# A change to a kernel

A Trainium2 kernel in Tile for eight cores. Each change is traced through the code before it is run; then its result is given, and at the end why.

## The inputs

From the reference program:

~~~python
D_MODEL = 1024
BATCH = 1
SEQ = 512
DEPTH = 1
DEC_BATCH = 1
DEC_SEQ = 1024
PAST_LEN = 128
D_RWKV = 512
RWKV_HEAD = 64
RWKV_HEADS = D_RWKV // RWKV_HEAD
W_LORA = 32
A_LORA = 32
G_LORA = 96
GN_EPS = 64e-5
C_CONV = 512
CONV_W = 31
LN_EPS = 1e-5
N_BRANCHES = 2
N_EXPERTS = 16
D_FF_EXPERT = 1024
CAPACITY_FACTOR = 2
RMS_EPS = 1e-6
RWKV_COLS = 3 * D_RWKV + 2 * W_LORA + 2 * A_LORA + G_LORA
IN_COLS = RWKV_COLS + 2 * C_CONV + N_BRANCHES * D_MODEL
kernel_name = "hybrid_rwkv7_conformer_ec_moe_encoder"
_drawn_inputs = setup_float32
def setup_float32(seed: int = 0) -> dict:
    key = jax.random.key(0)
    ks = jax.random.split(key, 32)
    L, D, E, F = DEPTH, D_MODEL, N_EXPERTS, D_FF_EXPERT
    f32 = jnp.float32
    nrm = lambda k, shape, s: jax.random.normal(k, shape, f32) * s
    return {
        "x_prompt": nrm(ks[0], (BATCH, SEQ, D), 1.0),
        "x_sample": nrm(ks[1], (DEC_BATCH, DEC_SEQ, D), 1.0),
        "norm_mix": 1.0 + nrm(ks[2], (L, D), 0.05),
        "w_in": nrm(ks[3], (L, D, IN_COLS), D ** -0.5),
        "shift_mu_prev": jax.random.uniform(ks[4], (L, RWKV_COLS), f32, 0.0, 0.5),
        "shift_mu_next": jax.random.uniform(ks[5], (L, RWKV_COLS), f32, 0.0, 0.5),
        "decay_w0": jax.random.uniform(ks[6], (L, 2, D_RWKV), f32, -5.0, -1.0),
        "decay_up": nrm(ks[7], (L, 2, W_LORA, D_RWKV), 0.1),
        "iclr_a0": nrm(ks[8], (L, 2, D_RWKV), 0.1),
        "iclr_up": nrm(ks[9], (L, 2, A_LORA, D_RWKV), 0.1),
        "gate_up": nrm(ks[10], (L, G_LORA, D_RWKV), G_LORA ** -0.5),
        "k_k": 0.85 + nrm(ks[11], (L, D_RWKV), 0.05),
        "k_a": 1.0 + nrm(ks[12], (L, D_RWKV), 0.05),
        "r_k": nrm(ks[13], (L, RWKV_HEADS, RWKV_HEAD), 0.1),
        "lnx_w": 1.0 + nrm(ks[14], (L, D_RWKV), 0.05),
        "lnx_b": nrm(ks[15], (L, D_RWKV), 0.02),
        "w_o_rwkv": nrm(ks[16], (L, D_RWKV, D), D_RWKV ** -0.5),
        "dw_kernel": nrm(ks[17], (L, CONV_W, C_CONV), CONV_W ** -0.5),
        "dw_bias": nrm(ks[18], (L, C_CONV), 0.02),
        "conv_ln_w": 1.0 + nrm(ks[19], (L, C_CONV), 0.05),
        "conv_ln_b": nrm(ks[20], (L, C_CONV), 0.02),
        "w_o_conv": nrm(ks[21], (L, C_CONV, D), C_CONV ** -0.5),
        "w_out": nrm(ks[22], (L, D, D), D ** -0.5),
        "norm_ffn": 1.0 + nrm(ks[23], (L, D), 0.05),
        "router_w": nrm(ks[24], (L, D, E), D ** -0.5),
        "router_b": nrm(ks[25], (L, E), 0.01),
        "exp_w_gate": nrm(ks[26], (L, E, D, F), D ** -0.5),
        "exp_w_up": nrm(ks[27], (L, E, D, F), D ** -0.5),
        "exp_w_down": nrm(ks[28], (L, E, F, D), F ** -0.5),
        "norm_final": 1.0 + nrm(ks[29], (D,), 0.05),
    }
def setup_float32(seed=0):
    import zlib
    import numpy as np
    out = dict(_drawn_inputs(seed))
    spreads = {}
    factors = {'decay_up': 4.592,
     'iclr_a0': 3.725,
     'k_k': 3.644,
     'k_a': 2.898,
     'lnx_w': 3.434,
     'lnx_b': 7.835,
     'dw_bias': 4.051,
     'conv_ln_b': 5.72,
     'router_b': 25.484,
     'conv_ln_w': 3.485,
     'norm_ffn': 2.703}
    for name, (base, spread) in spreads.items():
        noise = np.random.default_rng([zlib.crc32(name.encode()), seed]).standard_normal(out[name].shape)
        drawn = base * np.exp(spread * noise) if base else spread * noise
        out[name] = __import__('jax').numpy.asarray(drawn.astype(out[name].dtype))
    for name, factor in factors.items():
        out[name] = (out[name] * factor).astype(out[name].dtype)
    return out
def setup_inputs():
    return {k: jnp.asarray(v).astype(jnp.bfloat16) for k, v in setup_float32(0).items()}
~~~

## The kernel

This version passes the check below. Parts that the changes do not touch are left out, as marked.

~~~python
import numpy as np
import ml_dtypes
from concourse import mybir
import concourse.bass as bass
from concourse.kernels.custom_comms.mesh import tile_mesh_allgather_device, tile_mesh_alltoall_device
A = mybir.AluOpType
AF = mybir.ActivationFunctionType
BF = mybir.dt.bfloat16
F32 = mybir.dt.float32
HF = mybir.dt.float16
RG = [list(range(8))]
AXES = ("core_a", "core_b", "hbm")
def input_shard_spec():
    return {
        "x_prompt": (None, AXES, None),
        "x_sample": (None, AXES, None),
        "exp_w_gate": (None, AXES, None, None),
        "exp_w_up": (None, AXES, None, None),
        "exp_w_down": (None, AXES, None, None),
    }
def _dbg(tc, name, ap):
    pass
_ID, _I2, _GM, _LM, _U = 0, 128, 192, 832, 1600
_NCB = 1728
def _consts():
    p = np.arange(128)
    s = (p % 64)[:, None]
# ... lines 28 to 42 left out
    cf = np.zeros((128, 132), np.float32)
# ... lines 44 to 49 left out
def kernel(tc, ins, outs):
    nc = tc.nc
    V, S, G, PE, SY = nc.vector, nc.scalar, nc.gpsimd, nc.tensor, nc.sync
# ... lines 53 to 55 left out
    W = {k: (v[0] if k != "norm_final" else v[:]) for k, v in ins.items()}
    def bc(ap, shape):
        return ap.to_broadcast(shape)
    from contextlib import ExitStack
    with ExitStack() as es:
        cp = es.enter_context(tc.sbuf_pool(name="cp", bufs=1))
        es2 = ExitStack()
        ps = es2.enter_context(tc.psum_pool(name="ps", bufs=1))
        PSB = {"b": 3, "q": 2, "pj": 3}
        pid = SY.partition_id()
        def psum(tag="b", dt=F32):
            return ps.tile([128, 512] if dt == F32 else [128, 1024], dt, name=tag, tag=tag, bufs=PSB[tag])
        xs = cp.tile([128, 1024], BF, name="xs")
        xp = cp.tile([64, 1024], BF, name="xp")
        cf = cp.tile([128, 132], F32, name="cf")
        SY.dma_start(out=xs[:], in_=W["x_sample"])
        SY.dma_start(out=cf[:], in_=cf_d[:, :])
        SY.dma_start(out=xp[:], in_=W["x_prompt"])
        gm = cp.tile([128, 16], BF, name="gm")
        SY.dma_start(out=gm[:, 0:8], in_=W["norm_mix"].rearrange("(k p) -> p k", p=128))
        identf = cf[:, 0:128]
        sgn, nsgn = cf[:, 130:131], cf[:, 131:132]
        nh = cp.tile([128, 16], F32, name="nh")
        V.memset(nh[:], -0.5)
        ones = cp.tile([128, 128], HF, name="ones")
        V.memset(ones[:], 1.0)
        gmf = cp.tile([128, 16], F32, name="gmf")
        V.tensor_copy(gmf[:, 0:8], gm[:, 0:8])
        def rstd(ss, n, eps, P, tag):
            ms = cp.tile([128, 1], F32, name="ms_" + tag)
            V.tensor_scalar(ms[0:P], ss, 1.0 / n, eps, A.mult, A.add)
            r = cp.tile([128, 1], F32, name="rs_" + tag)
            G.tensor_tensor(r[0:P], ms[0:P], nh[0:P, 0:1], A.pow)
            return r[0:P]
        hT = {}
        for nm, xt, P in (("s", xs, 128), ("p", xp, 64)):
            junk = cp.tile([128, 1024], BF, name="junk", tag="junk")
            ss = cp.tile([128, 1], F32, name="ss" + nm)
            S.activation(junk[0:P], xt[:], AF.Square, accum_out=ss[0:P])
            r = rstd(ss[0:P], 1024, 1e-6, P, "x" + nm)
            dgf = cp.tile([128, 128], F32, name="dgf" + nm)
            dg = cp.tile([128, 2, 128], HF, name="dg" + nm)
# ... lines 98 to 100 left out
            hloc = cp.tile([128, 8, P], HF, name="hloc" + nm)
            kb = 512 // P
            for n in range(8 // kb):
                pt = psum()
                for k in range(kb):
                    for q in range(2):
                        PE.matmul(pt[:, k * P:(k + 1) * P], xt[:, (n * kb + k) * 128:(n * kb + k + 1) * 128], dg[0:P, q, 0:P], start=(q == 0), stop=(q == 1))
                V.tensor_tensor(hloc[:, n * kb:(n + 1) * kb], pt[:].rearrange("p (k t) -> p k t", k=kb), bc(gmf[:, n * kb:(n + 1) * kb].unsqueeze(2), [128, kb, P]), A.mult)
            ht = cp.tile([128, 8, 8, P], HF, name="hT" + nm, tag="wp" if P == 128 else "hTp", bufs=2 if P == 128 else 1)
            tile_mesh_allgather_device(tc, ht[:].rearrange("p r k t -> p r (k t)"), hloc[:].rearrange("p k t -> p (k t)"), "R p f -> S p R f", replica_groups=RG)
            hT[nm] = ht
        _dbg(tc, "hTs", hT["s"][:])
        w9 = cp.tile([128, 8, 1056], BF, name="w9", tag="wp", bufs=2)
        win = W["w_in"].rearrange("(k p) c -> p k c", p=128)
        h64 = pid * 64
        OFF = dict(R=0, K=128, V=256, L=320, G=448, U1=544, U2=672, GA=800, GB=928)
        SY.dma_start(out=w9[:, :, 320:544], in_=win[:, :, 1536:1760])
        SY.dma_start(out=w9[:, :, 0:64], in_=win[:, :, bass.ds(h64, 64)])
        SY.dma_start(out=w9[:, :, 128:192], in_=win[:, :, bass.ds(h64 + 512, 64)])
        SY.dma_start(out=w9[:, :, 256:320], in_=win[:, :, bass.ds(h64 + 1024, 64)])
        SY.dma_start(out=w9[:, :, 544:608], in_=win[:, :, bass.ds(h64 + 1760, 64)])
        SY.dma_start(out=w9[:, :, 672:736], in_=win[:, :, bass.ds(h64 + 1760 + 512, 64)])
        SY.dma_start(out=w9[:, :, 800:928], in_=win[:, :, bass.ds(pid * 128 + 2784, 128)])
        SY.dma_start(out=w9[:, :, 928:1056], in_=win[:, :, bass.ds(pid * 128 + 3808, 128)])
        for o in (0, 128, 544, 672):
            V.tensor_copy(w9[:, :, o + 64:o + 128], w9[:, :, o:o + 64])
        cb = cp.tile([128, _NCB], HF, name="cb")
        SY.dma_start(out=cb[:], in_=cb_d[:, :])
        ident = cb[:, _ID:_ID + 128]
        I2 = cb[:, _I2:_I2 + 64]
        vb = cp.tile([128, 24], BF, name="vb")
        V.memset(vb[:], 0.0)
        for hf in range(2):
            q = slice(hf * 64, hf * 64 + 64)
            for j, nm in enumerate(("shift_mu_prev", "shift_mu_next")):
                SY.dma_start(out=vb[q, j:6:2], in_=W[nm][0:1536].rearrange("(j h) -> h j", j=3)[bass.ds(h64, 64), :])
            SY.dma_start(out=vb[q, 10:11], in_=W["decay_w0"][hf, bass.ds(h64, 64)].unsqueeze(1))
            SY.dma_start(out=vb[q, 11:12], in_=W["iclr_a0"][hf, bass.ds(h64, 64)].unsqueeze(1))
            SY.dma_start(out=vb[q, 12:13], in_=W["k_k"][bass.ds(h64, 64)].unsqueeze(1))
            SY.dma_start(out=vb[q, 13:14], in_=W["k_a"][bass.ds(h64, 64)].unsqueeze(1))
            SY.dma_start(out=vb[q, 14:15], in_=W["r_k"][bass.ds(pid, 1), :].rearrange("a c -> c a"))
            SY.dma_start(out=vb[q, 15:16], in_=W["dw_bias"][bass.ds(h64, 64)].unsqueeze(1))
        SY.dma_start(out=vb[:, 6:7], in_=W["shift_mu_prev"][1536:1664].unsqueeze(1))
        SY.dma_start(out=vb[:, 7:8], in_=W["shift_mu_next"][1536:1664].unsqueeze(1))
        SY.dma_start(out=vb[0:96, 8:9], in_=W["shift_mu_prev"][1664:1760].unsqueeze(1))
        SY.dma_start(out=vb[0:96, 9:10], in_=W["shift_mu_next"][1664:1760].unsqueeze(1))
        vf = cp.tile([128, 36], F32, name="vf")
        V.tensor_copy(vf[:, 0:24], vb[:])
        V.tensor_tensor(vf[:, 24:29], vf[:, 0:10:2], vf[:, 1:10:2], A.add)
        V.tensor_scalar(vf[:, 24:29], vf[:, 24:29], -1.0, 1.0, A.mult, A.add)
# ... lines 151 to 153 left out
        rkb = cp.tile([128, 1], BF, name="rkb")
        V.tensor_copy(rkb[:], vb[:, 14:15])
        lup = cp.tile([128, 128], BF, name="lup")
# ... lines 157 to 160 left out
        gup = cp.tile([96, 64], BF, name="gup")
        SY.dma_start(out=gup[:], in_=W["gate_up"][:, bass.ds(h64, 64)])
        wc = cp.tile([128, 16], BF, name="wc")
        V.memset(wc[:], 0.0)
        SY.dma_start(out=wc[0:64, 0:16], in_=W["dw_kernel"][0:31:2, bass.ds(h64, 64)].rearrange("t c -> c t"))
        SY.dma_start(out=wc[64:128, 0:15], in_=W["dw_kernel"][1:31:2, bass.ds(h64, 64)].rearrange("t c -> c t"))
        wch = cp.tile([128, 16], BF, name="wch")
        V.tensor_scalar(wch[:], wc[:], 0.5, None, A.mult)
        D2 = cp.tile([128, 16, 64], BF, name="D2")
        V.tensor_tensor(D2[:], bc(I2.unsqueeze(1), [128, 16, 64]), bc(wch[:].unsqueeze(2), [128, 16, 64]), A.mult)
        lnx = cp.tile([128, 2, 64], BF, name="lnx")
        SY.dma_start(out=lnx[:, 0, :], in_=W["lnx_w"][bass.ds(h64, 64)].partition_broadcast(128))
        SY.dma_start(out=lnx[:, 1, :], in_=W["lnx_b"][bass.ds(h64, 64)].partition_broadcast(128))
        lnxh = cp.tile([128, 2, 64], BF, name="lnxh")
        V.tensor_scalar(lnxh[:], lnx[:], 0.5, None, A.mult)
        cln = cp.tile([128, 2, 512], BF, name="cln")
        SY.dma_start(out=cln[:, 0, :], in_=W["conv_ln_w"].partition_broadcast(128))
        SY.dma_start(out=cln[:, 1, :], in_=W["conv_ln_b"].partition_broadcast(128))
        nfin = cp.tile([128, 128], BF, name="nfin")
        SY.dma_start(out=nfin[:], in_=W["norm_final"][bass.ds(pid * 128, 128)].partition_broadcast(128))
        rtb = cp.tile([128, 16], BF, name="rtb")
        SY.dma_start(out=rtb[:], in_=W["router_b"].partition_broadcast(128))
        rtw = cp.tile([128, 8, 16], BF, name="rtw")
        SY.dma_start(out=rtw[:], in_=W["router_w"].rearrange("(k p) e -> p k e", p=128))
        SY.dma_start(out=gm[:, 8:16], in_=W["norm_ffn"].rearrange("(k p) -> p k", p=128))
        V.tensor_copy(gmf[:, 8:16], gm[:, 8:16])
        rtf = cp.tile([128, 8, 16], F32, name="rtf")
        V.tensor_tensor(rtf[:], rtw[:], bc(gmf[:, 8:16].unsqueeze(2), [128, 8, 16]), A.mult)
        rtg = cp.tile([128, 8, 2, 16], HF, name="rtg")
        V.tensor_copy(rtg[:, :, 0, :], rtf[:])
        V.tensor_tensor(rtg[:, :, 1, :], rtf[:], rtg[:, :, 0, :], A.subtract)
        class _Sized:
            BUFS = {"b2": 9, "b4": 4, "b6": 1, "big": 2}
            def tile(self, shape, dt, name, tag=None, bufs=None):
                n = 4 if dt == F32 else 2
                for d in shape[1:]:
                    n *= d
                for lim, tg in ((512, None), (2048, "b2"), (4096, "b4"), (6144, "b6")):
                    if n <= lim:
                        break
                else:
                    tg = tag
                if n <= 512 or tg is None:
                    return gpool.tile(shape, dt, name=name, tag=(tag or name))
                return gpool.tile(shape, dt, name=name, tag=tg, bufs=self.BUFS.get(tg, 1))
        def load_expert(nm, e, gate):
            if (nm, e) in (("down", 0), ("up", 0)):
                dst = cp.tile([128, 8, 1024], BF, name="w%s%d" % (nm, e), tag="wp", bufs=2)
            elif (nm, e) in (("gate", 0), ("down", 1)):
                dst = mpool.tile([128, 8, 1024], BF, name="w%s%d" % (nm, e), tag="w16")
            else:
                dst = tpool.tile([128, 8, 1024], BF, name="w%s%d" % (nm, e))
            for j in range(4):
                V.tensor_copy(dst[0:1, 2 * j, 0:1], gate)
            v = W["exp_w_" + nm][e].rearrange("(k p) f -> p k f", p=128)
            for j in range(4):
                SY.dma_start(out=dst[:, 2 * j:2 * j + 2], in_=v[:, 2 * j:2 * j + 2])
            return dst
        ycs = cp.tile([128, 8, 128], HF, name="ycs")
        ycp = cp.tile([64, 8, 128], HF, name="ycp")
        gts = cp.tile([128, 8, 2, 192], HF, name="gts")
        seqs = [("s", 1024, 128), ("p", 512, 64)]
        rw = es2.enter_context(tc.sbuf_pool(name="rw", bufs=1))
        cv = es2.enter_context(tc.sbuf_pool(name="cv", bufs=1))
        HB, FB = 11, 9
        def rhs(nm, k, n):
            if nm == "s":
                return hT["s"][:, 4 * n:4 * n + 4, k, :]
            return hT["p"][:, :, k, :]
        def project(nm, T, off, M, only=None):
            res = []
            for n in (range(T // 512) if only is None else (only,)):
                pt = psum("pj")
                for k in range(8):
                    PE.matmul(pt[0:M], w9[:, k, off:off + M], rhs(nm, k, n), start=(k == 0), stop=(k == 7))
                res.append(pt)
            return res
        def shifted(nm, T, off, M, ci, name, dt=HF):
            pts = project(nm, T, off, M)
            z = rw.tile([128, T], F32, name="zf" + nm, tag="f" + nm, bufs=FB)
            zo = rw.tile([128, T], HF, name=name + nm, tag="h" + nm, bufs=HB) if dt == HF else z
            for n, pt in enumerate(pts):
                S.activation(z[0:M, n * 512:n * 512 + 512], pt[0:M], AF.Copy, scale=vf[0:M, 24 + ci:25 + ci])
            for n, pt in enumerate(pts):
                a, L = n * 512, min(512, T - 1 - n * 512)
                V.scalar_tensor_tensor(z[0:M, a + 1:a + 1 + L], pt[0:M, 0:L], vf[0:M, 2 * ci:2 * ci + 1], z[0:M, a + 1:a + 1 + L], A.mult, A.add)
            for n, pt in enumerate(pts):
                a = n * 512
                b0 = 1 if n == 0 else 0
                V.scalar_tensor_tensor(zo[0:M, a + b0 - 1:a + 511], pt[0:M, b0:512], vf[0:M, 2 * ci + 1:2 * ci + 2], z[0:M, a + b0 - 1:a + 511], A.mult, A.add)
            if dt == HF:
                V.tensor_copy(zo[0:M, T - 1:T], z[0:M, T - 1:T])
            return zo
        ccb = cp.tile([128, 1], F32, name="ccb")
        V.memset(ccb[:], -0.5 * float(np.exp(-0.5)))
        hlf = cp.tile([128, 1], F32, name="hlf")
        V.memset(hlf[:], 0.5)
        sm = rw.tile([128, 1024], HF, name="sm")
        G.memset(sm[:], 1.0)
        G.memset(sm[:, 0:1024:64], 0.0)
        def rwkv(nm, T):
            NB, C = T // 128, T // 64
            NG = NB * 2
            SB = "b" if nm == "s" else "q"
            sub = {(1024,): [T], (2, 1024): [2, T], (16, 64): [C, 64], (8, 2, 128): [NB, 2, 128], (16, 320): [NG, 320], (8, 320): [NB, 320]}
            def t(shape, dt, name):
                shape = sub.get(tuple(shape), list(shape))
                n = 4 if dt == F32 else 2
                for d in shape:
                    n *= d
                if n == 2 * T:
                    return rw.tile([128] + shape, dt, name=name + nm, tag="h" + nm, bufs=HB)
                if n == 4 * T:
                    return rw.tile([128] + shape, dt, name=name + nm, tag="f" + nm, bufs=FB)
                return rw.tile([128] + shape, dt, name=name + nm)
            zl = shifted(nm, T, OFF["L"], 128, 3, "zl")
            zk = shifted(nm, T, OFF["K"], 128, 1, "zk", F32)
            zr = shifted(nm, T, OFF["R"], 128, 0, "zr", F32)
            zv = shifted(nm, T, OFF["V"], 64, 2, "zv")
            zg = shifted(nm, T, OFF["G"], 96, 4, "zg")
            if nm == "s":
                _dbg(tc, "zr", zr[:]); _dbg(tc, "zk", zk[:]); _dbg(tc, "zl", zl[:])
            tw = t([1024], HF, "tw")
            S.activation(tw[0:64, 0:T], zl[0:64, 0:T], AF.Tanh)
            th = t([1024], F32, "th")
            ta = t([1024], HF, "ta")
            for n in range(T // 512):
                c = slice(n * 512, n * 512 + 512)
                p1 = psum(SB)
                PE.matmul(p1[:], lup[0:64, :], tw[0:64, c], start=True, stop=True)
                S.activation(th[:, c], p1[:], AF.Tanh, scale=0.5, bias=vf[:, 30:31])
                p2 = psum(SB)
                PE.matmul(p2[:], lup[64:128, :], zl[64:128, c], start=True, stop=True)
                S.activation(ta[:, c], p2[:], AF.Tanh, scale=0.5, bias=vf[:, 31:32])
            cc = -0.5 * float(np.exp(-0.5))
            d1 = t([1024], F32, "d1")
# ... lines 297 to 317 left out
            DI = t([16, 64], HF, "DI")
# ... lines 319 to 336 left out
            AR = t([2, 1024], F32, "AR")
# ... lines 338 to 362 left out
            TP = 128 if nm == "s" else 64
# ... lines 364 to 381 left out
            g4 = lambda ap: ap.rearrange("p (b d) t -> p b d t", d=2)
            def lmask(l, dd):
                m = cb[:, _LM:_LM + 768].rearrange("p (d l t) -> p d l t", d=2, l=6)[:, :, l, :]
                return m
# ... lines 386 to 393 left out
            for l in range(1, 6):
# ... lines 395 to 399 left out
                for gb in range(NG // 8):
# ... lines 401 to 414 left out
                    if l < 5:
                        S.copy(Tn[:, gs, :], p2[:].rearrange("p (g t) -> p g t", t=64))
                    S.copy(TTn[:, gs, :], p3[:].rearrange("p (g t) -> p g t", t=64))
                Tm, TT = Tn, TTn
            if nm == "s":
                _dbg(tc, "TT", TT[:])
            X = t([8, 2, 128], HF, "X")
            tok = t([8, 320], HF, "tok")
            for b in range(NB):
                pt, pf = psum(SB, HF), psum(SB)
                tk = slice(b * 128, b * 128 + 128)
                PE.transpose(pt[:, 0:64], zv[0:64, tk], ident[0:64, 0:64])
                PE.transpose(pt[:, 128:256], Bh[:, tk], ident)
                PE.transpose(pt[:, 256:384], Kh[:, tk], ident)
                PE.transpose(pf[:, 0:128], AR[:, 0, tk], identf)
                S.copy(tok[:, b, 0:256], pt[:, 128:384])
                S.copy(tok[:, b, 256:320], pt[:, 0:64])
                S.activation(X[:, b, :, 0:64], pf[:, 0:128].rearrange("p (d c) -> p d c", d=2), AF.Copy, scale=-1.0)
            for b in range(NB):
                pa = psum(SB)
                for d in range(2):
                    for q in range(2):
                        r = slice(q * 64, q * 64 + 64)
                        PE.matmul(pa[r, d * 64:d * 64 + 64], Gs[r, 2 * b + d, 128:192], tok[r, b, 256:320], start=True, stop=True)
                V.tensor_copy(X[:, b, :, 64:128], pa[:, 0:128].rearrange("p (d c) -> p d c", d=2))
            WU = t([8, 2, 128], HF, "WU")
# ... lines 441 to 449 left out
            MT = t([16, 64], HF, "MT")
            PT = t([1024], HF, "PT")
            DN = t([16, 64], F32, "DN")
# ... lines 453 to 523 left out
            V.tensor_reduce(vr[0:TP], Qs, mybir.AxisListType.X, A.add)
            V.tensor_scalar(vr[0:TP], vr[0:TP], 1.0 / 64, 64e-5, A.mult, A.add)
            rs = t([8], F32, "rsg")
            G.tensor_tensor(rs[0:TP], vr[0:TP], nh[0:TP, 0:8], A.pow)
            V.tensor_tensor(Yt, Yt, bc(rs[0:TP].unsqueeze(2), [TP, 8, 64]), A.mult)
            V.tensor_tensor(Yt, Yt, bc(lnxh[0:TP, 0:1, :], [TP, 8, 64]), A.mult)
            V.tensor_tensor(Yt, Yt, bc(lnxh[0:TP, 1:2, :], [TP, 8, 64]), A.add)
            bv = t([8, 64], F32, "bv")
            if nm == "s":
                vt = tok[:, 0:8, 256:320]
            else:
                pt = psum(SB, HF)
                for r in range(8):
                    PE.transpose(pt[0:64, r * 64:r * 64 + 64], zv[0:64, r * 64:r * 64 + 64], ident[0:64, 0:64])
                vtt = t([8, 64], HF, "vtt")
                S.copy(vtt[0:64], pt[0:64, 0:512].rearrange("p (r c) -> p r c", c=64))
                vt = vtt[0:64]
            V.tensor_tensor(bv[0:TP], vt, bc(bon[0:TP].unsqueeze(2), [TP, 8, 64]), A.mult)
            V.tensor_tensor(Yt, Yt, bv[0:TP], A.add)
            tg = t([1024], HF, "tg")
            S.activation(tg[0:96, 0:T], zg[0:96, 0:T], AF.Tanh, scale=0.5)
            V.tensor_scalar(tg[0:96, 0:T], tg[0:96, 0:T], 1.0, None, A.add)
            pg = psum(SB)
            for b in range(8):
                PE.matmul(pg[0:TP, b * 64:b * 64 + 64], tg[0:96, b * TP:b * TP + TP], gup[:], start=True, stop=True)
            dst = (ycs if nm == "s" else ycp)[:, :, 0:64]
            V.tensor_tensor(dst, Yt, pg[0:TP].rearrange("p (b c) -> p b c", c=64), A.mult)
        def conv(nm, T):
            TP = T // 8
            c2 = cv.tile([128, T + 32], HF, name="c2" + nm)
            G.memset(c2[:], 0.0)
            for n in range(T // 512):
                u2 = project(nm, T, OFF["U2"], 128, n)[0]
                th = cv.tile([128, 512], HF, name="cth", tag="cth", bufs=2)
                S.activation(th[:], u2[:], AF.Tanh, scale=0.5)
                u1 = project(nm, T, OFF["U1"], 128, n)[0]
                V.scalar_tensor_tensor(c2[0:64, 15 + n * 512:15 + n * 512 + 512], th[0:64], 1.0, u1[0:64], A.add, A.mult)
                V.scalar_tensor_tensor(c2[64:128, 14 + n * 512:14 + n * 512 + 512], th[64:128], 1.0, u1[64:128], A.add, A.mult)
            co = cv.tile([128, T], HF, name="co" + nm)
            for n in range(T // 512):
                pc = psum("pj")
                for i in range(16):
                    PE.matmul(pc[0:64], D2[:, i, :], c2[:, n * 512 + 2 * i:n * 512 + 2 * i + 512], start=(i == 0), stop=(i == 15))
                S.activation(co[0:64, n * 512:n * 512 + 512], pc[0:64], AF.Identity, bias=vf[0:64, 15:16])
            pt = psum("b", HF)
            for r in range(8):
                PE.transpose(pt[0:TP, r * 64:r * 64 + 64], co[0:64, r * TP:r * TP + TP], ident[0:64, 0:64])
            S.copy((ycs if nm == "s" else ycp)[:, :, 64:128], pt[0:TP, 0:512].rearrange("p (r c) -> p r c", c=64))
        def gates(nm, T):
            TP = T // 8
            o = 0 if nm == "s" else 128
            for j, off in enumerate((OFF["GA"], OFF["GB"])):
                for n in range(T // 512):
                    pt = project(nm, T, off, 128, n)[0]
                    nr = 512 // TP
                    S.activation(gts[:, n * nr:(n + 1) * nr, j, o:o + TP], pt[:].rearrange("p (r t) -> p r t", t=TP), AF.Tanh, scale=0.5)
        for nm, T, _ in seqs:
            rwkv(nm, T)
        for nm, T, _ in seqs:
            conv(nm, T)
            gates(nm, T)
        woab = cp.tile([128, 8, 1024], BF, name="woab", tag="wp", bufs=2)
        woa, wob = woab[:, 0:4], woab[:, 4:8]
        SY.dma_start(out=woa, in_=W["w_o_rwkv"].rearrange("(k p) d -> p k d", p=128))
        SY.dma_start(out=wob, in_=W["w_o_conv"].rearrange("(k p) d -> p k d", p=128))
        wout = cp.tile([128, 8, 1024], BF, name="wout", tag="wp", bufs=2)
# ... lines 590 to 593 left out
        PSB = {"b": 8}
# ... lines 595 to 597 left out
        mp = rp = _Sized()
        rcs = rp.tile([128, 8, 128], HF, name="rcs")
        rcp = rp.tile([64, 8, 128], HF, name="rcp")
        grc = rp.tile([128, 8, 2, 192], HF, name="grc")
# ... lines 602 to 605 left out
        wts = [[load_expert(k, 0, rcp[0:1, 0, 0:1]) for k in ("gate", "up", "down")]]
        yT = mp.tile([128, 4, 192], HF, name="yT")
        sT = mp.tile([128, 4, 192], HF, name="sT")
        pya, pyb = psum("b", HF), psum("b", HF)
        for nm, rc, P, o in (("s", rcs, 128, 0), ("p", rcp, 64, 128)):
            st = mp.tile([128, 6], F32, name="bst" + nm)
            cl = mp.tile([128, 8, 64], HF, name="cl" + nm)
            V.tensor_copy(cl[0:P], rc[:, :, 64:128])
            yl = mp.tile([128, 8, 64], HF, name="yl" + nm)
# ... lines 615 to 618 left out
            mv = mp.tile([128, 2], F32, name="mv" + nm)
            V.bn_aggr(mv[0:P], st[0:P])
            r = rstd(mv[0:P, 1:2], 1, 1e-5, P, "cl" + nm)
            xn = mp.tile([128, 512], F32, name="xnc" + nm)
# ... lines 623 to 625 left out
            th = mp.tile([128, 512], F32, name="thc" + nm)
            S.activation(th[0:P], xn[0:P], AF.Tanh, scale=0.5)
            tb = mp.tile([128, 512], HF, name="tb" + nm)
# ... lines 629 to 634 left out
        mix = mp.tile([128, 8, 192], HF, name="mix")
        for m in range(8):
# ... lines 637 to 641 left out
            m1 = mp.tile([128, 192], F32, name="m1", tag="m1", bufs=2)
            m2 = mp.tile([128, 192], F32, name="m2", tag="m2", bufs=2)
# ... lines 644 to 646 left out
        x2, x2b, xnb, afs = {}, {}, {}, mp.tile([128, 8, 4], F32, name="afs")
        V.memset(afs[:], 0.0)
        xnT = mp.tile([128, 8, 192], HF, name="xnT")
        xall = {}
        for nm, xt, P, o in (("s", xs, 128, 0), ("p", xp, 64, 128)):
            x2t = mp.tile([128, 1024], F32, name="x2" + nm)
# ... lines 653 to 658 left out
            junk = mp.tile([128, 1024], BF, name="junk2", tag="junk2")
            ss = mp.tile([128, 1], F32, name="ss2" + nm)
            S.activation(junk[0:P], x2t[0:P], AF.Square, accum_out=ss[0:P])
            r = rstd(ss[0:P], 1024, 1e-6, P, "f" + nm)
            xb = mp.tile([128, 1024], HF, name="xnb" + nm)
            V.tensor_scalar(xb[0:P], x2t[0:P], r, None, A.mult)
            x2[nm], xnb[nm] = x2t, xb
            x2b[nm] = gpool.tile([128, 1024], BF, name="x2b" + nm)
# ... lines 667 to 676 left out
            lg = mp.tile([128, 16], F32, name="lg" + nm)
            V.tensor_tensor(lg[0:P], pl[0:P, 0:16], rtb[0:P], A.add)
            mx = mp.tile([128, 4], F32, name="mx" + nm)
            V.tensor_reduce(mx[0:P, 0:1], lg[0:P], mybir.AxisListType.X, A.max, negate=True)
            S.activation(lg[0:P], lg[0:P], AF.Exp, bias=mx[0:P, 0:1], accum_out=mx[0:P, 1:2])
            V.reciprocal(mx[0:P, 2:3], mx[0:P, 1:2])
            c = slice(0, 2) if nm == "s" else slice(2, 4)
            V.tensor_scalar(afs[0:P, :, c], lg[0:P].rearrange("p (r e) -> p r e", e=2), mx[0:P, 2:3], None, A.mult)
        afc = mp.tile([128, 8, 4], F32, name="afc")
        tile_mesh_alltoall_device(tc, afc[:], afs[:], replica_groups=RG)
        for nm, P in (("s", 128), ("p", 64)):
            xa = mp.tile([128, 8, 1024], HF, name="xall" + nm, tag="big")
# ... lines 689 to 691 left out
        for nm, P in (("s", 128), ("p", 64)):
            xr = mpool.tile([128, 8, 128], BF, name="x2r" + nm)
            tile_mesh_alltoall_device(tc, xr[0:P], x2b[nm][0:P].rearrange("p (r c) -> p r c", r=8), replica_groups=RG)
            x2r[nm] = xr
        selx = mpool.tile([128, 2560], HF, name="selx")
        selT = [selx[:, e * 1024:e * 1024 + 1024] for e in range(2)]
        selTp = selx[:, 2048:2560]
        gsl = mpool.tile([128, 8], F32, name="gsl")
        sels = mp.tile([128, 8, 2, 128], HF, name="sels")
        selp = mp.tile([64, 8, 128], HF, name="selp")
        Um = cb[:, _U:_U + 128]
        for nm, P, T, o in (("s", 128, 1024, 0), ("p", 64, 512, 2)):
            for e in range(2):
                rows = mp.tile([128, 1024], F32, name="rows", tag="rows", bufs=2)
# ... lines 706 to 711 left out
                tie = mp.tile([128, 8, P], HF, name="tie", tag="tie", bufs=2)
# ... lines 713 to 716 left out
                for r in range(8):
                    a = afc[0:P, r, o + e:o + e + 1]
                    mk = mp.tile([128, 1024], HF, name="mk", tag="mk", bufs=3)
# ... lines 720 to 723 left out
                    for n in range(T // 512):
                        own = n == (r * P) // 512
                        PE.matmul(pk[n][:], ones[0:P, :], mk[0:P, n * 512:n * 512 + 512], start=(r == 0), stop=(r == 7 and not own))
                        if own:
                            PE.matmul(pk[n][:, r * P - n * 512:hi - n * 512], ones[0:P, :], tie[0:P, r, 0:P], start=False, stop=(r == 7))
                for n in range(T // 512):
                    c = slice(n * 512, n * 512 + 512)
                    if nm == "s":
                        V.tensor_scalar(selT[e][:, c], pk[n][:], cf[:, 128:129], None, A.is_equal)
                    else:
                        h = slice(e * 64, e * 64 + 64)
                        V.tensor_scalar(selTp[h, c], pk[n][h], cf[h, 129:130], None, A.is_equal)
                    h = slice(0, 128) if nm == "s" else slice(e * 64, e * 64 + 64)
                    io = cf[h, 128:129] if nm == "s" else cf[h, 129:130]
                    jk = mp.tile([128, 512], HF, name="jk", tag="jk", bufs=2)
                    V.scalar_tensor_tensor(jk[h], pk[n][h], io, rows[h, c], A.is_equal, A.mult, accum_out=gsl[h, 2 * e + n:2 * e + n + 1] if nm == "s" else gsl[h, 4:5])
                if nm == "s":
                    V.tensor_tensor(gsl[:, 2 * e:2 * e + 1], gsl[:, 2 * e:2 * e + 1], gsl[:, 2 * e + 1:2 * e + 2], A.add)
                    pt = psum("b", HF)
                    for r in range(8):
                        PE.transpose(pt[:, r * 128:r * 128 + 128], selT[e][:, r * 128:r * 128 + 128], ident)
                    S.copy(sels[:, :, e, :], pt[:].rearrange("p (r s) -> p r s", s=128))
        pt = psum("b", HF)
        for r in range(8):
            PE.transpose(pt[0:64, r * 128:r * 128 + 128], selTp[:, r * 64:r * 64 + 64], ident)
        S.copy(selp[:], pt[0:64].rearrange("p (r s) -> p r s", s=128))
        _dbg(tc, "selT0", selT[0][:]); _dbg(tc, "selTp", selTp[:])
        xe = mpool.tile([128, 8, 2, 192], BF, name="xe")
        for k in range(8):
            px = psum()
            c = slice(k * 128, k * 128 + 128)
            for r in range(8):
                PE.matmul(px[:, 0:256], xall["s"][:, r, c], sels[:, r].rearrange("p e s -> p (e s)"), start=(r == 0), stop=(r == 7))
            for r in range(8):
                PE.matmul(px[:, 256:384], xall["p"][0:64, r, c], selp[:, r, :], start=(r == 0), stop=(r == 7))
            S.activation(xe[:, k, :, 0:128], px[:, 0:256].rearrange("p (e s) -> p e s", e=2), AF.Copy, scale=gmf[:, 8 + k:9 + k])
            V.tensor_scalar(xe[:, k, :, 128:192], px[:, 256:384].rearrange("p (e s) -> p e s", e=2), gmf[:, 8 + k:9 + k], None, A.mult)
        es3.close()
        tpool = es.enter_context(tc.sbuf_pool(name="tp", bufs=1))
        wts.append([load_expert(k, 1, xe[0:1, 7, 0, 0:1]) for k in ("gate", "up", "down")])
        selA = tpool.tile([128, 8, 2560], HF, name="selA")
        tile_mesh_allgather_device(tc, selA[:], selx[:], "R p f -> S p R f", replica_groups=RG)
        ysd = tpool.tile([128, 8, 3, 128], BF, name="ysd", tag="y6", bufs=2)
        yrc = tpool.tile([128, 8, 3, 128], BF, name="yrc", tag="y6", bufs=2)
        for e in range(2):
            hid = mpool.tile([128, 8, 192], BF, name="hid", tag="hid", bufs=2)
            for f in range(8):
                pg = psum()
                c = slice(f * 128, f * 128 + 128)
                for k in range(8):
                    PE.matmul(pg[:, 0:192], wts[e][0][:, k, c], xe[:, k, e, :], start=(k == 0), stop=(k == 7))
                for k in range(8):
                    PE.matmul(pg[:, 192:384], wts[e][1][:, k, c], xe[:, k, e, :], start=(k == 0), stop=(k == 7))
                sg = mpool.tile([128, 192], BF, name="sg", tag="sg", bufs=2)
                S.activation(sg[:], pg[:, 0:192], AF.Silu)
                V.tensor_tensor(hid[:, f, :], sg[:], pg[:, 192:384], A.mult)
            for n in range(2):
                c = slice(n * 512, n * 512 + 512)
                py = psum()
                for f in range(8):
                    PE.matmul(py[:], hid[:, f, 0:128], wts[e][2][:, f, c], start=(f == 0), stop=(f == 7))
                S.activation(ysd[:, 4 * n:4 * n + 4, e, :], py[:].rearrange("p (r c) -> p r c", c=128), AF.Copy, scale=gsl[:, 2 * e:2 * e + 1])
                h = slice(e * 64, e * 64 + 64)
                py = psum()
                for f in range(8):
                    PE.matmul(py[h], hid[:, f, 128:192], wts[e][2][:, f, c], start=(f == 0), stop=(f == 7))
                V.tensor_scalar(ysd[h, 4 * n:4 * n + 4, 2, :], py[h].rearrange("p (r c) -> p r c", c=128), gsl[h, 4:5], None, A.mult)
        tile_mesh_alltoall_device(tc, yrc[:].rearrange("p r j c -> p r (j c)"), ysd[:].rearrange("p r j c -> p r (j c)"), replica_groups=RG)
        x3 = {}
        sq3 = tpool.tile([128, 128], BF, name="sq3")
        ssq = tpool.tile([128, 16], F32, name="ssq")
        V.memset(ssq[:], 0.0)
        for nm, P in (("s", 128), ("p", 64)):
            x3t = tpool.tile([128, 8, 128], F32, name="x3" + nm, tag="y6" if nm == "s" else "x3p", bufs=2 if nm == "s" else 1)
# ... lines 798 to 811 left out
        sqa = tpool.tile([128, 8, 16], F32, name="sqa")
        tile_mesh_allgather_device(tc, sqa[:], ssq[:], "R p f -> S p R f", replica_groups=RG)
        sst = tpool.tile([128, 16], F32, name="sst")
        V.tensor_reduce(sst[:], sqa[:].rearrange("p r i -> p i r"), mybir.AxisListType.X, A.add)
        V.tensor_scalar(sst[:], sst[:], 1.0 / 1024, 1e-6, A.mult, A.add)
        rso = tpool.tile([128, 16], F32, name="rso")
        G.tensor_tensor(rso[:], sst[:], nh[:], A.pow)
        bufs = {}
# ... lines 820 to 822 left out
        for nm, P, o, i0, ni, out in (("s", 128, 0, 0, 4, outs[1]), ("s", 128, 0, 4, 4, outs[1]), ("p", 64, 8, 0, 4, outs[0]), ("p", 64, 8, 4, 4, outs[0])):
            tg = "%s%d" % (nm, i0)
            ob = tpool.tile([128, ni, 128], BF, name="ob" + tg, tag="ob", bufs=2)
# ... lines 826 to 834 left out
~~~

## The check

Each version is built for the chip and then run in the instruction-level simulator with its race detector on. The run must end, and the outputs must be finite and agree with the reference within bounds. A version can fail by a data race, a semaphore race, a deadlock, NaN or inf, wrong values, a read of memory that it has not written, or a refusal by the build. The simulator fills memory that was never written with NaN and refuses most reads of bytes that still belong to an earlier tile. Tile gives a tile its slot at its first write; tiles of one tag take their slots in the order in which the code first writes them, while other ready work may be reordered; a deadlock over slots is found when the kernel is built.

## Change 1, to the kernel above

~~~diff
--- before.py
+++ after.py
@@ -110,20 +110,16 @@
             tile_mesh_allgather_device(tc, ht[:].rearrange("p r k t -> p r (k t)"), hloc[:].rearrange("p k t -> p (k t)"), "R p f -> S p R f", replica_groups=RG)
             hT[nm] = ht
         _dbg(tc, "hTs", hT["s"][:])
-        w9 = cp.tile([128, 8, 1056], BF, name="w9", tag="wp", bufs=2)
+        w9 = cp.tile([128, 8, 800], BF, name="w9", tag="wp", bufs=2)
         win = W["w_in"].rearrange("(k p) c -> p k c", p=128)
         h64 = pid * 64
-        OFF = dict(R=0, K=128, V=256, L=320, G=448, U1=544, U2=672, GA=800, GB=928)
-        SY.dma_start(out=w9[:, :, 320:544], in_=win[:, :, 1536:1760])
-        SY.dma_start(out=w9[:, :, 0:64], in_=win[:, :, bass.ds(h64, 64)])
-        SY.dma_start(out=w9[:, :, 128:192], in_=win[:, :, bass.ds(h64 + 512, 64)])
-        SY.dma_start(out=w9[:, :, 256:320], in_=win[:, :, bass.ds(h64 + 1024, 64)])
-        SY.dma_start(out=w9[:, :, 544:608], in_=win[:, :, bass.ds(h64 + 1760, 64)])
-        SY.dma_start(out=w9[:, :, 672:736], in_=win[:, :, bass.ds(h64 + 1760 + 512, 64)])
-        SY.dma_start(out=w9[:, :, 800:928], in_=win[:, :, bass.ds(pid * 128 + 2784, 128)])
-        SY.dma_start(out=w9[:, :, 928:1056], in_=win[:, :, bass.ds(pid * 128 + 3808, 128)])
-        for o in (0, 128, 544, 672):
-            V.tensor_copy(w9[:, :, o + 64:o + 128], w9[:, :, o:o + 64])
+        OFF = dict(L=0, RK=128, U2=256, UV=320, G=448, GA=544, GB=672)
+        SY.dma_start(out=w9[:, :, 0:128], in_=win[:, :, 1536:1664])
+        for o, c in ((128, h64), (192, h64 + 512), (256, h64 + 1760 + 512), (320, h64 + 1760), (384, h64 + 1024)):
+            SY.dma_start(out=w9[:, :, o:o + 64], in_=win[:, :, bass.ds(c, 64)])
+        SY.dma_start(out=w9[:, :, 448:544], in_=win[:, :, 1664:1760])
+        SY.dma_start(out=w9[:, :, 544:672], in_=win[:, :, bass.ds(pid * 128 + 2784, 128)])
+        SY.dma_start(out=w9[:, :, 672:800], in_=win[:, :, bass.ds(pid * 128 + 3808, 128)])
         cb = cp.tile([128, _NCB], HF, name="cb")
         SY.dma_start(out=cb[:], in_=cb_d[:, :])
         ident = cb[:, _ID:_ID + 128]
@@ -133,7 +129,9 @@
         for hf in range(2):
             q = slice(hf * 64, hf * 64 + 64)
             for j, nm in enumerate(("shift_mu_prev", "shift_mu_next")):
-                SY.dma_start(out=vb[q, j:6:2], in_=W[nm][0:1536].rearrange("(j h) -> h j", j=3)[bass.ds(h64, 64), :])
+                SY.dma_start(out=vb[q, j:j + 1], in_=W[nm][bass.ds(h64 + 512 * hf, 64)].unsqueeze(1))
+                if hf:
+                    SY.dma_start(out=vb[q, 2 + j:3 + j], in_=W[nm][bass.ds(h64 + 1024, 64)].unsqueeze(1))
             SY.dma_start(out=vb[q, 10:11], in_=W["decay_w0"][hf, bass.ds(h64, 64)].unsqueeze(1))
             SY.dma_start(out=vb[q, 11:12], in_=W["iclr_a0"][hf, bass.ds(h64, 64)].unsqueeze(1))
             SY.dma_start(out=vb[q, 12:13], in_=W["k_k"][bass.ds(h64, 64)].unsqueeze(1))
@@ -235,22 +233,41 @@
                     PE.matmul(pt[0:M], w9[:, k, off:off + M], rhs(nm, k, n), start=(k == 0), stop=(k == 7))
                 res.append(pt)
             return res
-        def shifted(nm, T, off, M, ci, name, dt=HF):
-            pts = project(nm, T, off, M)
+        def shift(nm, T, pts, rows, ci, name, dt=HF):
+            q = rows
             z = rw.tile([128, T], F32, name="zf" + nm, tag="f" + nm, bufs=FB)
             zo = rw.tile([128, T], HF, name=name + nm, tag="h" + nm, bufs=HB) if dt == HF else z
             for n, pt in enumerate(pts):
-                S.activation(z[0:M, n * 512:n * 512 + 512], pt[0:M], AF.Copy, scale=vf[0:M, 24 + ci:25 + ci])
+                S.activation(z[q, n * 512:n * 512 + 512], pt[q], AF.Copy, scale=vf[q, 24 + ci:25 + ci])
             for n, pt in enumerate(pts):
                 a, L = n * 512, min(512, T - 1 - n * 512)
-                V.scalar_tensor_tensor(z[0:M, a + 1:a + 1 + L], pt[0:M, 0:L], vf[0:M, 2 * ci:2 * ci + 1], z[0:M, a + 1:a + 1 + L], A.mult, A.add)
+                V.scalar_tensor_tensor(z[q, a + 1:a + 1 + L], pt[q, 0:L], vf[q, 2 * ci:2 * ci + 1], z[q, a + 1:a + 1 + L], A.mult, A.add)
             for n, pt in enumerate(pts):
                 a = n * 512
                 b0 = 1 if n == 0 else 0
-                V.scalar_tensor_tensor(zo[0:M, a + b0 - 1:a + 511], pt[0:M, b0:512], vf[0:M, 2 * ci + 1:2 * ci + 2], z[0:M, a + b0 - 1:a + 511], A.mult, A.add)
+                V.scalar_tensor_tensor(zo[q, a + b0 - 1:a + 511], pt[q, b0:512], vf[q, 2 * ci + 1:2 * ci + 2], z[q, a + b0 - 1:a + 511], A.mult, A.add)
             if dt == HF:
-                V.tensor_copy(zo[0:M, T - 1:T], z[0:M, T - 1:T])
+                V.tensor_copy(zo[q, T - 1:T], z[q, T - 1:T])
             return zo
+        def shifted(nm, T, off, M, ci, name, dt=HF):
+            return shift(nm, T, project(nm, T, off, M), slice(0, M), ci, name, dt)
+        lo, hi = slice(0, 64), slice(64, 128)
+        c2s = {}
+        def conv_in(nm, T):
+            c2 = cv.tile([128, T + 32], HF, name="c2" + nm)
+            G.memset(c2[:], 0.0)
+            uvs = []
+            for n in range(T // 512):
+                u2 = project(nm, T, OFF["U2"], 64, n)[0]
+                th = cv.tile([128, 512], HF, name="cth", tag="cth", bufs=2)
+                S.activation(th[lo], u2[lo], AF.Tanh, scale=0.5)
+                uv = project(nm, T, OFF["UV"], 128, n)[0]
+                V.scalar_tensor_tensor(c2[lo, 15 + n * 512:15 + n * 512 + 512], th[lo], 1.0, uv[lo], A.add, A.mult)
+                uvs.append(uv)
+            zv = shift(nm, T, uvs, hi, 1, "zv")
+            SY.dma_start(out=c2[hi, 0:T + 31], in_=c2[lo, 1:T + 32])
+            c2s[nm] = c2
+            return zv
         ccb = cp.tile([128, 1], F32, name="ccb")
         V.memset(ccb[:], -0.5 * float(np.exp(-0.5)))
         hlf = cp.tile([128, 1], F32, name="hlf")
@@ -274,12 +291,16 @@
                     return rw.tile([128] + shape, dt, name=name + nm, tag="f" + nm, bufs=FB)
                 return rw.tile([128] + shape, dt, name=name + nm)
             zl = shifted(nm, T, OFF["L"], 128, 3, "zl")
-            zk = shifted(nm, T, OFF["K"], 128, 1, "zk", F32)
-            zr = shifted(nm, T, OFF["R"], 128, 0, "zr", F32)
-            zv = shifted(nm, T, OFF["V"], 64, 2, "zv")
+            zrk = shifted(nm, T, OFF["RK"], 128, 0, "zrk", F32)
+            zr, zk = t([1024], F32, "zr"), t([1024], F32, "zk")
+            for q in (lo, hi):
+                SY.dma_start(out=zk[q, 0:T], in_=zrk[hi, 0:T])
+            for q in (lo, hi):
+                SY.dma_start(out=zr[q, 0:T], in_=zrk[lo, 0:T])
+            zv = conv_in(nm, T)
             zg = shifted(nm, T, OFF["G"], 96, 4, "zg")
             if nm == "s":
-                _dbg(tc, "zr", zr[:]); _dbg(tc, "zk", zk[:]); _dbg(tc, "zl", zl[:])
+                pass
             tw = t([1024], HF, "tw")
             S.activation(tw[0:64, 0:T], zl[0:64, 0:T], AF.Tanh)
             th = t([1024], F32, "th")
@@ -423,7 +444,7 @@
             for b in range(NB):
                 pt, pf = psum(SB, HF), psum(SB)
                 tk = slice(b * 128, b * 128 + 128)
-                PE.transpose(pt[:, 0:64], zv[0:64, tk], ident[0:64, 0:64])
+                PE.transpose(pt[:, 0:64], zv[64:128, tk], ident[64:128, 64:128])
                 PE.transpose(pt[:, 128:256], Bh[:, tk], ident)
                 PE.transpose(pt[:, 256:384], Kh[:, tk], ident)
                 PE.transpose(pf[:, 0:128], AR[:, 0, tk], identf)
@@ -534,7 +555,7 @@
             else:
                 pt = psum(SB, HF)
                 for r in range(8):
-                    PE.transpose(pt[0:64, r * 64:r * 64 + 64], zv[0:64, r * 64:r * 64 + 64], ident[0:64, 0:64])
+                    PE.transpose(pt[0:64, r * 64:r * 64 + 64], zv[64:128, r * 64:r * 64 + 64], ident[64:128, 64:128])
                 vtt = t([8, 64], HF, "vtt")
                 S.copy(vtt[0:64], pt[0:64, 0:512].rearrange("p (r c) -> p r c", c=64))
                 vt = vtt[0:64]
@@ -550,24 +571,18 @@
             V.tensor_tensor(dst, Yt, pg[0:TP].rearrange("p (b c) -> p b c", c=64), A.mult)
         def conv(nm, T):
             TP = T // 8
-            c2 = cv.tile([128, T + 32], HF, name="c2" + nm)
-            G.memset(c2[:], 0.0)
-            for n in range(T // 512):
-                u2 = project(nm, T, OFF["U2"], 128, n)[0]
-                th = cv.tile([128, 512], HF, name="cth", tag="cth", bufs=2)
-                S.activation(th[:], u2[:], AF.Tanh, scale=0.5)
-                u1 = project(nm, T, OFF["U1"], 128, n)[0]
-                V.scalar_tensor_tensor(c2[0:64, 15 + n * 512:15 + n * 512 + 512], th[0:64], 1.0, u1[0:64], A.add, A.mult)
-                V.scalar_tensor_tensor(c2[64:128, 14 + n * 512:14 + n * 512 + 512], th[64:128], 1.0, u1[64:128], A.add, A.mult)
-            co = cv.tile([128, T], HF, name="co" + nm)
-            for n in range(T // 512):
-                pc = psum("pj")
-                for i in range(16):
-                    PE.matmul(pc[0:64], D2[:, i, :], c2[:, n * 512 + 2 * i:n * 512 + 2 * i + 512], start=(i == 0), stop=(i == 15))
-                S.activation(co[0:64, n * 512:n * 512 + 512], pc[0:64], AF.Identity, bias=vf[0:64, 15:16])
+            c2, H2 = c2s[nm], T // 2
+            co = cv.tile([128, H2], HF, name="co" + nm)
+            pc = psum("pj")
+            for i in range(16):
+                for q in range(2):
+                    r = slice(q * 64, q * 64 + 64)
+                    PE.matmul(pc[r, 0:H2], D2[:, i, :], c2[:, q * H2 + 2 * i:q * H2 + 2 * i + H2], start=(i == 0), stop=(i == 15))
+            S.activation(co[:], pc[:, 0:H2], AF.Identity, bias=vf[:, 15:16])
             pt = psum("b", HF)
             for r in range(8):
-                PE.transpose(pt[0:TP, r * 64:r * 64 + 64], co[0:64, r * TP:r * TP + TP], ident[0:64, 0:64])
+                q = slice((r // 4) * 64, (r // 4) * 64 + 64)
+                PE.transpose(pt[0:TP, r * 64:r * 64 + 64], co[q, (r % 4) * TP:(r % 4) * TP + TP], ident[q, q])
             S.copy((ycs if nm == "s" else ycp)[:, :, 64:128], pt[0:TP, 0:512].rearrange("p (r c) -> p r c", c=64))
         def gates(nm, T):
             TP = T // 8
@@ -684,6 +699,8 @@
             V.tensor_scalar(afs[0:P, :, c], lg[0:P].rearrange("p (r e) -> p r e", e=2), mx[0:P, 2:3], None, A.mult)
         afc = mp.tile([128, 8, 4], F32, name="afc")
         tile_mesh_alltoall_device(tc, afc[:], afs[:], replica_groups=RG)
+        afh = mp.tile([128, 8, 4], HF, name="afh")
+        V.tensor_copy(afh[:], afc[:])
         for nm, P in (("s", 128), ("p", 64)):
             xa = mp.tile([128, 8, 1024], HF, name="xall" + nm, tag="big")
             tile_mesh_allgather_device(tc, xa[0:P], xnb[nm][0:P], "R p f -> S p R f", replica_groups=RG)
@@ -733,12 +750,7 @@
                     else:
                         h = slice(e * 64, e * 64 + 64)
                         V.tensor_scalar(selTp[h, c], pk[n][h], cf[h, 129:130], None, A.is_equal)
-                    h = slice(0, 128) if nm == "s" else slice(e * 64, e * 64 + 64)
-                    io = cf[h, 128:129] if nm == "s" else cf[h, 129:130]
-                    jk = mp.tile([128, 512], HF, name="jk", tag="jk", bufs=2)
-                    V.scalar_tensor_tensor(jk[h], pk[n][h], io, rows[h, c], A.is_equal, A.mult, accum_out=gsl[h, 2 * e + n:2 * e + n + 1] if nm == "s" else gsl[h, 4:5])
                 if nm == "s":
-                    V.tensor_tensor(gsl[:, 2 * e:2 * e + 1], gsl[:, 2 * e:2 * e + 1], gsl[:, 2 * e + 1:2 * e + 2], A.add)
                     pt = psum("b", HF)
                     for r in range(8):
                         PE.transpose(pt[:, r * 128:r * 128 + 128], selT[e][:, r * 128:r * 128 + 128], ident)
@@ -747,6 +759,16 @@
         for r in range(8):
             PE.transpose(pt[0:64, r * 128:r * 128 + 128], selTp[:, r * 64:r * 64 + 64], ident)
         S.copy(selp[:], pt[0:64].rearrange("p (r s) -> p r s", s=128))
+        pgs = psum()
+        for e in range(2):
+            for r in range(8):
+                PE.matmul(pgs[:, e:e + 1], sels[:, r, e, :], afh[:, r, e:e + 1], start=(r == 0), stop=(r == 7))
+        pgp = psum()
+        for r in range(8):
+            PE.matmul(pgp[:, 0:2], selp[:, r, :], afh[0:64, r, 2:4], start=(r == 0), stop=(r == 7))
+        V.tensor_copy(gsl[:, 0:2], pgs[:, 0:2])
+        V.tensor_copy(gsl[0:64, 4:5], pgp[0:64, 0:1])
+        V.tensor_copy(gsl[64:128, 4:5], pgp[64:128, 1:2])
         _dbg(tc, "selT0", selT[0][:]); _dbg(tc, "selTp", selTp[:])
         xe = mpool.tile([128, 8, 2, 192], BF, name="xe")
         for k in range(8):
@@ -762,6 +784,7 @@
         tpool = es.enter_context(tc.sbuf_pool(name="tp", bufs=1))
         wts.append([load_expert(k, 1, xe[0:1, 7, 0, 0:1]) for k in ("gate", "up", "down")])
         selA = tpool.tile([128, 8, 2560], HF, name="selA")
+        V.tensor_copy(selA[0:1, 0, 0:1], wts[1][1][0:1, 7, 0:1])
         tile_mesh_allgather_device(tc, selA[:], selx[:], "R p f -> S p R f", replica_groups=RG)
         ysd = tpool.tile([128, 8, 3, 128], BF, name="ysd", tag="y6", bufs=2)
         yrc = tpool.tile([128, 8, 3, 128], BF, name="yrc", tag="y6", bufs=2)
@@ -782,7 +805,7 @@
                 py = psum()
                 for f in range(8):
                     PE.matmul(py[:], hid[:, f, 0:128], wts[e][2][:, f, c], start=(f == 0), stop=(f == 7))
-                S.activation(ysd[:, 4 * n:4 * n + 4, e, :], py[:].rearrange("p (r c) -> p r c", c=128), AF.Copy, scale=gsl[:, 2 * e:2 * e + 1])
+                S.activation(ysd[:, 4 * n:4 * n + 4, e, :], py[:].rearrange("p (r c) -> p r c", c=128), AF.Copy, scale=gsl[:, e:e + 1])
                 h = slice(e * 64, e * 64 + 64)
                 py = psum()
                 for f in range(8):
~~~

### Trace

1. Hunks in order.
 - w9 shrinks to 800 columns per k, with a new OFF map and new column loads. The duplicating `V.tensor_copy` loop goes.
 - vb columns 0..3 hold R|K in the two halves and V in the high half.
 - `shift` takes a row slice; `conv_in` is new (pj banks, c2, cth, an SBUF-to-SBUF DMA).
 - rwkv: zrk is projected once, and zr and zk are filled by DMA. zv now lives on partitions 64..127.
 - Two transposes read `zv[64:128]`.
 - conv: pc holds two halves, co is [128, T/2], and the transposes read rows `q`.
 - afh is new. gsl now comes from matmuls instead of the jk accumulation. A gating copy goes into selA. The gsl index becomes `e`.

2. w9 columns. L is 0:128 from 1536. RK is 128:256, with h64 (R) at 128 and h64+512 (K) at 192. U2 is at 256 from h64+2272. UV puts h64+1760 at 320 and h64+1024 (V) at 384. G is 448:544 from 1664:1760, GA 544:672, GB 672:800. All 800 columns are written, and every offset in OFF falls where it is loaded. The tag "wp" also holds 16384-byte tiles, so 12800 bytes fit.

3. vb. For hf=0, `vb[q, j:j + 1]` takes mu at h64 (R, low rows). For hf=1 it takes h64+512 (K, high rows), and columns 2 and 3 take h64+1024 (V, high rows). `V.memset(vb[:], 0.0)` covers the rest. The sum `vf[:, 0:10:2]` plus `vf[:, 1:10:2]` gives column 24 for RK and 25 for V. ci=0 with 128 rows and ci=1 with hi therefore read the right scales. ci=3 and ci=4 are untouched.

4. `shift` with hi: z, pt, zo and vf all start at partition 64. `scalar_tensor_tensor` has one PSUM tensor and one SBUF tensor, so the operands are legal. First trip n=0: a=0, L=512, writes 1..512 after both Copy passes. n=1: L=511, writes 513..1023. The last column is copied by `zo[q, T - 1:T]`. Closed.

5. Could pj (3 banks) deadlock in conv_in? For s the order is u2_0, uv_0, u2_1, uv_1. uv_0 stays live, u2_1 takes the third bank, and uv_1 takes u2_0's bank, which is freed by its Tanh. u2_0's release depends only on that activation, so there is no cycle. For p there is one trip.

6. Tag "f" (9 slots): zl's z, zrk, zk, zr, zv's z and zg's z are six first writes where there were five. Every tile from zk onward, and all later ones, moves by one place. The distances among them stay the same; only short-lived zrk is inserted. No deadlock follows. The h tag count is unchanged.

7. zk and zr: `out=zk[q, 0:T], in_=zrk[hi, 0:T]` for both q fills 128 rows; likewise zr from lo. This gives the old duplicated layout, F32 to F32, with plain DMA and tracked dependencies.

8. c2: the old high half held u at 14+t, the low half at 15+t, so hi[x]=lo[x+1]. `c2[hi, 0:T + 31]` from `c2[lo, 1:T + 32]` does that, and the memset covers column T+31. Closed by the memset and those bounds.

9. Who reads zv's low half now? The printed readers are the two transposes, both moved to 64:128 with `ident[64:128, 64:128]`, an identity block if ident is one (_consts is partly left out). Lines 297 to 523 are largely left out; whether they use zv is not seen. Names `lo` and `hi`: the later `hi - n*512` rebinding comes after every rwkv call, so the closures have already run.

10. conv matmuls: for i=0, q=0 writes `pc[0:64]` and q=1 writes `pc[64:128]`, interleaved. Does the second start clear the first group's bits? The Trainium skill (PSUM) says the zero region is the bank times the 32-partition quadrants written. Quadrants 0,1 and 2,3 are disjoint, so no. Both use all 128 rows (K=128). The last read for s, i=15, q=1, is 512+30 to 1054, within 1056. For p it is 256+30+256=542, within 544. bias vf column 15 is loaded for both halves.

11. conv transposes: `q = slice((r // 4) * 64, ...)`, then `PE.transpose(pt[0:TP, r * 64:r * 64 + 64], co[q, ...], ident[q, q])`.
 - s, r=0: operands on partitions 0..63, so K=64 in row groups 0,1; output pt[0:128, 0:64].
 - r=3: the same rows, output columns 192:256.
 - r=4: operands on 64..127, row groups 2,3; output pt[0:128, 256:320].
 - r=7: the same rows, columns 448:512.
 pt is one HF tile of 2 KiB, one bank. Every output starts at partition 0, so r=3 and r=4 write the same bank and the same quadrants from disjoint row tiles.
 Does anything order them? They are adjacent TensorE instructions with no wait between, and the only reader, `S.copy(... pt[0:TP, 0:512] ...)`, follows all eight. Queue order is issue order; the Trainium skill (TensorE) says matmuls in different row groups run concurrently, a few ns apart. The PSUM page says two TensorE writes from different row tiles of one tiling mode into one bank × quadrant raise PSUM_COLLISION. Tile gives two TensorE instructions queue order only, so it adds no wait here. The old code used `co[0:64]` for all r, a single row tile. For p the output is pt[0:64], and r=3/r=4 meet the same way.

12. Does the printed passing code already contain that pattern? `PE.matmul(pa[r, ...], Gs[r, ...], tok[r, ...])` uses two row tiles, but output rows r differ, hence different quadrants. p1 and p2 are separate tiles. `zv[64:128]` followed by `Bh[:, tk]` overlaps in row groups, since Bh takes all 128 rows. So step 11 is new, and no printed line closes it.

13. gsl: `sels[:, r, e, :]` by `afh[:, r, e:e + 1]` sums over tokens p and ranks r to [slot, 1]. The e=1 group starts after e=0 has stopped, so cleared bits do no harm. pgp uses 64 rows; columns 0 and 1 go to rows 0:64 and 64:128 of gsl column 4. afh is written whole, because afs is memset before the exchange. fp16 rounding of the gate is about 2^-11, below bf16's. Readers use `gsl[:, e:e + 1]` and column 4, both written.

14. selA gate: wts[1][1] is up of expert 1; element row 7 is written by its last DMA (6:8). The copy precedes the gather into selA, so a write-after-write edge exists. up depends on xe, not on selA, so there is no cycle. afh is 64 bytes.

15. Weighing: arithmetic, layouts, slots and bounds hold in the printed lines. The one open fault is step 11, met in conv on every core at r=3 to r=4: unordered row-tile writes to one bank and quadrant. Forecast: a PSUM bank conflict, reported as a race. The remaining doubt is whether the simulator overlaps two transposes in one queue.

Verdict before the run: it fails with a data race (chance of passing: 38 in 100).

### Result

The version failed with a data race.

~~~text
concourse.bass_interp.WorkerRaceCondition: Worker process crashed during simulation: 1 (exit code 1), 2 (exit code 1), 3 (exit code 1), 4 (exit code 1), 5 (exit code 1), 6 (exit code 1), 7 (exit code 1), 8 (exit code 1)
Worker 1 raised bass_rust.PsumBankConflict: PSUM bank conflict (core 0): PE WRITE(b_2592) and the earlier PE WRITE(b_2592) both use PSUM bank 0, partitions 0-31, and nothing orders them: the earlier instruction is PE instruction #2794 and engine PE is only synchronized with PE instructions through #2763. PSUM collision: two Tensor Engine matmuls from different row tiles (stationary operands at SBUF partitions 0 and 64, tiling mode 64x128) write the same PSUM bank quadrant (partitions 0-127 and 0-127) without ordering. The PE array runs different row tiles of one tiling mode concurrently; on tr [cut]
Prior Instruction I-2596 :  PE Matmult out=[dt.float16@b_2592_set+192:[[1024, 128], [1, 64]]] in=[dt.float16@cb_205_set:[[1728, 64], [1, 64]], dt.float16@cos_2557_set+384:[[512, 64], [1, 128]]] start_tensor_calc=True stop_tensor_calc=True is_transpose=True tile_size=(64, 128) tile_position=(0, 0) ldweights=False  layer=timed_kernel
Current Instruction I-2597 :  PE Matmult out=[dt.float16@b_2592_set+256:[[1024, 128], [1, 64]]] in=[dt.float16@cb_205_set+110656:[[1728, 64], [1, 64]], dt.float16@cos_2557_set+32768:[[512, 64], [1, 128]]] start_tensor_calc=True stop_tensor_calc=True is_transpose=True tile_size=(64, 128) tile_position=(64, 0) ldweights=False  layer=timed_kernel
Prior Instruction Traceback:
File "kernel.py", line 598, in kernel
conv(nm, T)
File "kernel.py", line 585, in conv
PE.transpose(pt[0:TP, r * 64:r * 64 + 64], co[q, (r % 4) * TP:(r % 4) * TP + TP], ident[q, q])
~~~

## Trying a fix

Step 11 of the trace found this: I-2596 is r=3 (`co` rows 0:64, `+192`), I-2597 is r=4 (rows 64:128, `+256`), both in `b_2592`, bank 0. Here each of the two row tiles gets its own PSUM tile; the two-half `co` stays, and no other printed lines share the slip.

~~~diff
--- before.py
+++ after.py
@@ -580,9 +580,10 @@
                     PE.matmul(pc[r, 0:H2], D2[:, i, :], c2[:, q * H2 + 2 * i:q * H2 + 2 * i + H2], start=(i == 0), stop=(i == 15))
             S.activation(co[:], pc[:, 0:H2], AF.Identity, bias=vf[:, 15:16])
-            pt = psum("b", HF)
+            pts = (psum("b", HF), psum("b", HF))
             for r in range(8):
                 q = slice((r // 4) * 64, (r // 4) * 64 + 64)
-                PE.transpose(pt[0:TP, r * 64:r * 64 + 64], co[q, (r % 4) * TP:(r % 4) * TP + TP], ident[q, q])
-            S.copy((ycs if nm == "s" else ycp)[:, :, 64:128], pt[0:TP, 0:512].rearrange("p (r c) -> p r c", c=64))
+                PE.transpose(pts[r // 4][0:TP, (r % 4) * 64:(r % 4) * 64 + 64], co[q, (r % 4) * TP:(r % 4) * TP + TP], ident[q, q])
+            for g in range(2):
+                S.copy((ycs if nm == "s" else ycp)[:, 4 * g:4 * g + 4, 64:128], pts[g][0:TP, 0:256].rearrange("p (r c) -> p r c", c=64))
         def gates(nm, T):
             TP = T // 8
~~~

Each PSUM tile now takes four transposes from one row tile, and two live tiles never share a bank. Tag `b` has three slots, of which two are held here and each is freed by its own `S.copy`, so no slot cycle arises. The copies fill ranks 0:4 and 4:8 in the old order. What remains is a later fault, in the `gsl` matmuls or the `selA` gate, which the stopped run had not reached. Chance of passing: 84 in 100.

The patched version passed the check.

The run confirms that with one PSUM tile per row tile the detector finds no race, and that the `gsl` matmuls and the `selA` gate, which the stopped run had not reached, pass too; the patched version was not run on a chip. The patch cures the fault and keeps the two-half `co`. It costs one more `b` bank during `conv` and a second `S.copy`.

## Why change 1 failed

The rule is in the message and in the Trainium skill's PSUM page: TensorE writes from different row tiles of one tiling mode into one bank and quadrant must be ordered by software. Before the change `co[0:64, ...]` served every r, so there was a single row tile.

A chip is at risk too: the PSUM page measured error 1004 for such matmul pairs at four or more fp32 columns, and silently wrong sums at one or two. This exact transpose pair was not run on a chip.

The trace in hindsight. Step 11 decided it, and the result settles step 15's doubt: the detector treats two transposes of one queue as unordered when they write one bank and quadrant from different row tiles of one tiling mode. Step 12's "no printed line closes it" holds. Step 9 rested partly on left-out lines (297 to 523, and part of `_consts` for `ident`), and step 6 partly on lines 297 to 523. The patched version leaves those places unchanged and passed, so nothing in them failed the check.

To carry over. When a change makes transposes or matmuls of one tiling mode take their operands from different row tiles, as here from partitions 0..63 and 64..127, check whether their outputs share a PSUM bank and quadrant with nothing that orders the writes; if so, order them, or give each row tile its own PSUM tile.
